# A change to a kernel

A Trainium2 kernel in Tile for eight cores. Each change is traced through the code before it is run; then its result is given, and at the end why.

## The inputs

From the reference program:

~~~python
D_MODEL = 1024
BATCH = 1
SEQ = 128
DEPTH = 2
DEC_BATCH = 1
DEC_SEQ = 256
PAST_LEN = 128
GRID_W = 64
HEAD_DIM = 64
D_ATT = D_MODEL // 2
D_CMLP = D_MODEL // 4
D_CONV = D_MODEL - D_ATT - D_CMLP
D_MIX = D_ATT + D_CMLP + D_CONV
H_ATT = D_ATT // HEAD_DIM
H_CMLP = D_CMLP // HEAD_DIM
CHUNK = 128
CONV_W = 3
NA_KH = 8
NA_KW = 16
NA_QB = 16
NA_KB = 32
D_IN = 3 * D_ATT + 2 * D_CMLP + 3 * D_CONV
D_FF = 2816
N_EXPERTS = 8
TOP_K = 2
N_MOD = 6
EPS = 1e-6
NEG_INF = -1e30
N_DENSE = (DEPTH + 1) // 2
N_MOE = DEPTH // 2
kernel_name = "hybrid_natten_gmlp_shortconv_dit_step"
_drawn_inputs = setup_float32
def setup_float32(seed: int = 0) -> dict:
    key = jax.random.key(0)
    ks = jax.random.split(key, 24)
    nrm = lambda k, shape, s: jax.random.normal(k, shape, jnp.float32) * s
    cache_shape = (DEC_BATCH, DEPTH, PAST_LEN, H_ATT, HEAD_DIM)
    return {
        'x_prompt': nrm(ks[0], (BATCH, SEQ, D_MODEL), 1.0),
        'x_sample': nrm(ks[1], (DEC_BATCH, DEC_SEQ, D_MODEL), 1.0),
        'cache_k': nrm(ks[2], cache_shape, 1.0),
        'cache_v': nrm(ks[3], cache_shape, 1.0),
        'c': nrm(ks[4], (DEC_BATCH, D_MODEL), 1.0),
        'c_ctx': nrm(ks[5], (D_MODEL,), 1.0),
        'w_ada': nrm(ks[6], (DEPTH, D_MODEL, N_MOD * D_MODEL), 0.5 * D_MODEL ** -0.5),
        'b_ada': nrm(ks[7], (DEPTH, N_MOD * D_MODEL), 0.01),
        'norm_g': 1.0 + nrm(ks[8], (DEPTH, 4, D_MODEL), 0.01),
        'w_in': nrm(ks[9], (DEPTH, D_MODEL, D_IN), D_MODEL ** -0.5),
        'w_out': nrm(ks[10], (DEPTH, D_MIX, D_MODEL), D_MIX ** -0.5),
        'rpb': nrm(ks[11], (DEPTH, H_ATT, 2 * NA_KH - 1, 2 * NA_KW - 1), 0.1),
        'g_v': 1.0 + nrm(ks[12], (DEPTH, D_CMLP), 0.01),
        'w_s': nrm(ks[13], (DEPTH, H_CMLP, CHUNK, CHUNK), CHUNK ** -0.5),
        'b_s': 1.0 + nrm(ks[14], (DEPTH, H_CMLP, CHUNK), 0.01),
        'w_conv': nrm(ks[15], (DEPTH, D_CONV, CONV_W), CONV_W ** -0.5),
        'w_ffn_gu': nrm(ks[16], (N_DENSE, D_MODEL, 2 * D_FF), D_MODEL ** -0.5),
        'w_ffn_d': nrm(ks[17], (N_DENSE, D_FF, D_MODEL), D_FF ** -0.5),
        'w_router': nrm(ks[18], (N_MOE, D_MODEL, N_EXPERTS), D_MODEL ** -0.5),
        'w_moe_gu': nrm(ks[19], (N_MOE, N_EXPERTS, D_MODEL, 2 * D_FF), D_MODEL ** -0.5),
        'w_moe_d': nrm(ks[20], (N_MOE, N_EXPERTS, D_FF, D_MODEL), D_FF ** -0.5),
    }
def setup_float32(seed=0):
    import zlib
    import numpy as np
    out = dict(_drawn_inputs(seed))
    spreads = {}
    factors = {'rpb': 200.0,
     'g_v': 141.561,
     'b_s': 200.0,
     'cache_k': 8.0,
     'cache_v': 5.527,
     'norm_g': 2.875}
    for name, (base, spread) in spreads.items():
        noise = np.random.default_rng([zlib.crc32(name.encode()), seed]).standard_normal(out[name].shape)
        drawn = base * np.exp(spread * noise) if base else spread * noise
        out[name] = __import__('jax').numpy.asarray(drawn.astype(out[name].dtype))
    for name, factor in factors.items():
        out[name] = (out[name] * factor).astype(out[name].dtype)
    return out
def setup_inputs():
    return {k: jnp.asarray(v).astype(jnp.bfloat16) for k, v in setup_float32(0).items()}
~~~

## The kernel

This version passes the check below. Parts that the changes do not touch are left out, as marked.

~~~python
import numpy as np
import ml_dtypes
import concourse.bass as bass
from concourse import mybir
BF = mybir.dt.bfloat16
F32 = mybir.dt.float32
I32 = mybir.dt.int32
ALU = mybir.AluOpType
AF = mybir.ActivationFunctionType
AX = mybir.AxisListType
GROUPS = [list(range(8))]
ALL = ("core_a", "core_b", "hbm")
PAIR = ("core_a", "core_b")
EPS = 1e-6
def input_shard_spec():
    return {
        "cache_k": (None, None, None, ALL, None),
        "cache_v": (None, None, None, ALL, None),
        "c": (None, ALL),
        "c_ctx": (ALL,),
        "w_ada": (None, ALL, None),
        "rpb": (None, ALL, None, None),
# ... lines 23 to 29 left out
def _window_mask():
    c = np.arange(64)
    start = np.clip(c - 8, 0, 48)
    valid = (c[None, :] >= start[:, None]) & (c[None, :] < start[:, None] + 16)
    m = np.where(valid, 0.0, -1e30).astype(np.float32)
    return np.tile(m, (2, 4)).astype(ml_dtypes.bfloat16)
def kernel(tc, ins, outs):
    nc = tc.nc
    V, S, G, T, SP = nc.vector, nc.scalar, nc.gpsimd, nc.tensor, nc.sync
    W = 384
    SYNC = mybir.DependencyInfo(mybir.DependencyClass.Sync, mybir.DependencyReason.DATA)
# ... lines 41 to 43 left out
    iota_d = nc.inline_tensor(np.tile(np.arange(1, W + 1), (128, 1)).astype(np.float16))
    scr = [nc.dram_tensor(f"toep{l}", [64, 7, 128], BF) for l in range(2)]
# ... lines 46 to 52 left out
    ):
        psp = [psum_main]
        def ps(shape, dt=F32):
            n = int(np.prod(shape[1:]))
            full = psp[0].tile([128, 512 if dt == F32 else 1024], dt, name="ps", tag="ps")
            v = full[: shape[0], :n]
            if len(shape) == 3:
                v = v.rearrange("p (a b) -> p a b", a=shape[1])
            elif len(shape) == 4:
                v = v.rearrange("p (a b c) -> p a b c", a=shape[1], b=shape[2])
            return v
        def kt(shape, dt, name, tag=None):
            return keep.tile(shape, dt, name=name, tag=tag or name)
# ... lines 66 to 91 left out
        def table(func):
            S.activation(dmy[:, 1:2], dmy[:, 0:1], func)
        craw = kt([128, 2], BF, "craw")
        S.dma_start(out=craw[:, 0:1], in_=ins["c_ctx"][:].rearrange("(p o) -> p o", o=1))
        table(AF.Silu)
        wada = {}
        def load_ada(l, j):
            t = ring.tile([128, 2048], BF, name="w", tag="w")
            d = SP.dma_start(out=t[:], in_=ins["w_ada"][l, :, j * 2048:(j + 1) * 2048])
            wada[l, j] = t
            return d
# ... lines 103 to 105 left out
        S.activation(csil[:], craw[:], AF.Silu)
        ident = kt([128, 128], BF, "ident")
        stg1 = kt([96, 128], BF, "stg1", tag="stg1")
        xr = kt([128, 3, 1024], BF, "xr", tag="b0")
# ... lines 110 to 112 left out
        stg2 = kt([64, 128], BF, "stg2")
        SP.dma_start(out=ident[:], in_=ident_d[:, :])
        SP.dma_start(out=stg1[:], in_=ins["b_ada"][:, :].rearrange("l (n p) -> (l n) p", p=128))
        SP.dma_start(out=stg2[:], in_=ins["norm_g"][:, :, :].rearrange("l f (n p) -> (l f n) p", p=128))
# ... lines 117 to 119 left out
        def after(dma, send):
            tc.add_manual_dep(dma.ins, send, SYNC, reason="keep the DMA engines free for the exchange")
        def load_win(l, dep, mid=lambda: None):
            t = tmp.tile([128, 8, 352], BF, name="win", tag="win", bufs=1)
            w = ins["w_in"]
            offs = [(1024, 64, 256), (1792, 32, 320), (0, 64, 0), (512, 64, 64), (1536, 32, 128), (2048, 32, 160),
                    (2304, 32, 192), (2560, 32, 224)]
            for i, (src, n, dst) in enumerate(offs):
                d = SP.dma_start(out=t[:, :, dst:dst + n],
                                 in_=w[l, :, bass.ds(pid * n + src, n)].rearrange("(k p) c -> p k c", p=128))
                if i == 0 and dep:
                    after(d, dep)
                if i == 3:
                    mid()
            return t
        def load_wout(l, dep=None, js=(0, 1, 2, 3)):
            ts = []
            w = ins["w_out"]
            for j in js:
                t = ring.tile([128, 2, 1024], BF, name="w", tag="w")
                d = SP.dma_start(out=t[0:64], in_=w[l, 128 * j:128 * j + 128, :].rearrange("(r p) n -> p r n", p=64))
                if j == js[0] and dep:
                    after(d, dep)
                SP.dma_start(out=t[64:96], in_=w[l, 512 + 64 * j:512 + 64 * j + 64, :].rearrange("(r p) n -> p r n", p=32))
                SP.dma_start(out=t[96:128], in_=w[l, 768 + 64 * j:768 + 64 * j + 64, :].rearrange("(r p) n -> p r n", p=32))
                ts.append(t)
            return ts
        moe_w = []
        ex_id = (pid % 4, 7 - pid % 4)
        fcol = (pid // 4) * 1408
        def load_moe(n, dep=None):
            gu, wd = ins["w_moe_gu"], ins["w_moe_d"]
            for i in range(n):
                j = len(moe_w)
                if j < 22:
                    e, i2 = j // 11, j % 11
                    x = bass.ds(ex_id[e], 1)
                    if j == 18:
                        t = hall[:].rearrange("p a b c -> p (a b c)")[:, 0:2048].rearrange("p (k c) -> p k c", k=8)
                    elif j == 19:
                        t = kt([128, 8, 256], BF, "wx", tag="fs")
                    else:
                        t = ring.tile([128, 8, 256], BF, name="w", tag="w")
                    if i2 < 10:
                        parts = [(0, (i2 // 2) * 256 + (i2 % 2) * 2816, 256)]
                    else:
                        parts = [(0, 1280, 128), (128, 1280 + 2816, 128)]
                    for o, c, m in parts:
                        d = SP.dma_start(out=t[:, :, o:o + m],
                                         in_=gu[0, x, :, bass.ds(fcol + c, m)].rearrange("e (k p) c -> p (e k) c", p=128))
                        if i == 0 and dep and o == 0:
                            after(d, dep)
                else:
                    t = ring.tile([128, 2, 1024], BF, name="w", tag="w")
                    j -= 22
                    if j < 10:
                        e, r = j // 5, (j % 5) * 256
                        parts = [(slice(0, 2), e, r, 256)]
                    else:
                        parts = [(slice(e, e + 1), e, 1280, 128) for e in range(2)]
                    for k, e, r, m in parts:
                        d = SP.dma_start(out=t[:, k, :], in_=wd[0, bass.ds(ex_id[e], 1), r:r + m, :].rearrange("e (k p) n -> p (e k) n", p=128))
                        if i == 0 and dep:
                            after(d, dep)
                moe_w.append(t)
        def w_up(e, f):
            if f == 10:
                t = moe_w[e * 11 + 10]
                return t[:, :, 0:128], t[:, :, 128:256]
            b, h = e * 11 + f // 2 * 2, (f % 2) * 128
            return moe_w[b][:, :, h:h + 128], moe_w[b + 1][:, :, h:h + 128]
        def w_down(e, f):
            return moe_w[32][:, e, :] if f == 10 else moe_w[22 + e * 5 + f // 2][:, f % 2, :]
        wsr = kt([128, 2, 128], BF, "wsr")
        ckr = kt([128, 2, 64], BF, "ckr")
# ... lines 195 to 208 left out
        def load_toep(l):
            for h in range(2):
                for t in range(2):
                    src = bass.AP(scr[l], (3 - 2 * t - h) * 128 + 63, [[7 * 128 - 1, 64], [128, 4], [1, 64]])
                    SP.dma_start(out=toep2[h * 64:h * 64 + 64, l, t, :].rearrange("p (a b) -> p a b", a=4), in_=src)
        def load_params_a():
            for l in range(2):
                SP.dma_start(out=scr[l][:, :, :], in_=pad[:, l])
            SP.dma_start(out=ckr[:], in_=ins["cache_k"][0, :, :, 0, :].rearrange("l t d -> t l d"))
            SP.dma_start(out=mask[:], in_=mask_d[:, :])
        def load_params_b():
            load_toep(0)
            load_ada(0, 1)
            SP.dma_start(out=wcv[:], in_=ins["w_conv"][:, :, :].rearrange("l c j -> c l j"))
            SP.dma_start(out=wsr[:], in_=ins["w_s"][:, 0].rearrange("l p q -> p l q"))
            SP.dma_start(out=gvb2[:], in_=ins["g_v"][:, :].unsqueeze(0).broadcast_to([128, 2, 32]))
            load_ada(0, 2)
            SP.dma_start(out=cv2[:], in_=ins["cache_v"][0, :, :, 0, :].rearrange("l t d -> t l d"))
            for l in range(2):
                SP.dma_start(out=bsr2[:, l, :].rearrange("p (c q) -> p c q", c=3), in_=ins["b_s"][l, 0:1, :].unsqueeze(1).broadcast_to([1, 3, 128]))
            SP.dma_start(out=xo[0:16, :], in_=ins["x_prompt"][0, bass.ds(pid * 16, 16), :])
            SP.dma_start(out=xo[16:48, :], in_=ins["x_sample"][0, bass.ds(pid * 32, 32), :])
        def load_moe_params():
            SP.dma_start(out=tri[:], in_=tri_d[:, :])
            SP.dma_start(out=iot[:], in_=iota_d[:, :])
            SP.dma_start(out=wrr[:], in_=ins["w_router"][0].rearrange("(k p) e -> p k e", p=128))
        def warm(n):
            p = ps([128, 512])
            for _ in range(n):
                T.matmul(p, lhsT=ones, rhs=wide[:], start=True, stop=True)
        with tc.collective(replica_groups=GROUPS, shared_outs=[b[:] for b in shared], sems=24) as cc:
            semi = iter(range(24))
            def send(dst, src, pat, kind="repeat"):
                sem = cc.sems[next(semi)]
                inc = cc.remote_dma_broadcast_einops(dst, src, remote_sem=sem, **{kind: pat})
                cc.wait_inc(sem, inc, acquire=[dst])
                return cc.last_trigger.ins.name
            warm(8)
            chl = kt([128, 4], BF, "chl")
            V.tensor_copy(chl[:, 0:2], csil[:])
            V.tensor_tensor(chl[:, 2:4], csil[:], chl[:, 0:2], ALU.subtract)
            mod = [kt([128, 6, 8, 2], F32, f"mod{l}") for l in range(2)]
            def ada_part(l, j, msend, off):
                p = ps([128, 16, 4])
                w = wada[l, j]
                for n in range(16):
                    T.matmul(p[:, n, :], lhsT=w[:, n * 128:(n + 1) * 128], rhs=chl[:], start=True, stop=True)
                V.tensor_reduce(msend[:, off:off + 32].rearrange("p (n s) -> p n s", s=2),
                                p.rearrange("p n (h s) -> p n s h", h=2), AX.X, ALU.add)
            def ada_sum(l, i0, i1, recv):
                n = (i1 - i0) * 16
                mv = mod[l][:, i0:i1].rearrange("p i d s -> p (i d s)")
                V.tensor_reduce(mv, recv[:].rearrange("p r f -> p f r"), AX.X, ALU.add)
                bv = bT[:, l * 48 + i0 * 8:l * 48 + i1 * 8]
                V.tensor_tensor(mod[l][:, i0:i1].rearrange("p i d s -> p (i d) s"),
                                mod[l][:, i0:i1].rearrange("p i d s -> p (i d) s"),
                                bv.unsqueeze(2).broadcast_to([128, n // 2, 2]), ALU.add)
# ... lines 266 to 275 left out
            rx = kt([128, 3], F32, "rx")
            warm(12)
            bT = kt([128, 96], F32, "bT")
            p = ps([128, 96], BF)
            T.transpose(p, stg1[:], ident[0:96, 0:96])
            V.tensor_copy(bT[:], p)
            gT = kt([128, 2, 4, 8], F32, "gT")
            p = ps([128, 64], BF)
            T.transpose(p, stg2[:], ident[0:64, 0:64])
            V.tensor_copy(gT[:].rearrange("p a b c -> p (a b c)"), p)
            identF = kt([128, 128], F32, "identF")
            V.tensor_copy(identF[:], ident[:])
            identf = identF[0:48, 0:48]
            def rsqrt_mean(out, in_, scale, n):
                t = tmp.tile([128, 3], F32, name="rsm", tag="rsm")
                V.tensor_scalar(t[:in_.shape[0], :n], in_, scale, EPS, ALU.mult, ALU.add)
                G.tensor_tensor(out, t[:in_.shape[0], :n], mhalf[:in_.shape[0], :n], ALU.pow)
# ... lines 293 to 298 left out
            def gb(l, f):
                return gT[:, l, f, :].unsqueeze(2).broadcast_to([128, 8, 2])
            V.scalar_tensor_tensor(Am[0][:], mod[0][:, 1], 1.0, gb(0, 0), ALU.add, ALU.mult)
            V.tensor_scalar(xn[:, 0, :], xr[:, 0, :], rx[:, 0:1], None, ALU.mult)
            S.activation(xn[:, 2, :], xr[:, 2, :], AF.Copy, scale=rx[:, 2:3])
            V.tensor_scalar(xn[:, 1, :], xr[:, 1, :], rx[:, 1:2], None, ALU.mult)
            warm(6)
            pxn = [ps([128, 2, 384], BF) for _ in range(3)] + [ps([128, 1, 384], BF) for _ in range(2)]
            def pxk(k):
                return pxn[k // 2][:, k % 2, :] if k < 6 else pxn[k - 3][:, 0, :]
            for t in (0, 1, 2):
                for k in range(8):
                    T.transpose(pxk(k)[:, t * 128:(t + 1) * 128], xn[:, t, k * 128:(k + 1) * 128], ident[:])
            hT0 = kt([128, 8, 384], BF, "hT0", tag="b2")
            for k in (0, 2, 1, 3, 4, 7, 5, 6):
                p = pxk(k)
                for s_, a, b in ((0, 0, 128), (1, 128, 384)):
                    if k in (2, 3, 7):
                        S.activation(hT0[:, k, a:b], p[:, a:b], AF.Identity, scale=Am[0][:, k, s_:s_ + 1], bias=mod[0][:, 0, k, s_:s_ + 1])
                    else:
                        V.tensor_scalar(hT0[:, k, a:b], p[:, a:b], Am[0][:, k, s_:s_ + 1], mod[0][:, 0, k, s_:s_ + 1], ALU.mult, ALU.add)
            table(AF.Gelu_apprx_tanh)
# ... lines 321 to 324 left out
            wrf = kt([128, 8, 8], F32, "wrf")
            xT = kt([128, 8, 48], F32, "xT")
            def trans_k(l):
                p = ps([64, 128], BF)
                T.transpose(p, ckr[:, l, :], ident[:])
                V.tensor_copy(kcT[l][:], p)
            def trans_w(l):
                p = ps([128, 128], BF)
                T.transpose(p, wsr[:, l, :], ident[:])
                V.tensor_copy(wsT[l][:], p)
            def conv_diag(l):
                for j in range(3):
                    V.tensor_scalar(dw[l][:, j, :], ident[0:32, 0:32], wcf[:, l, j:j + 1], None, ALU.mult)
            def mix_params(l):
                V.scalar_tensor_tensor(Af[l][:], mod[l][:, 4], 1.0, gb(l, 2), ALU.add, ALU.mult)
                V.tensor_tensor(Gm[l][:], mod[l][:, 2], gb(l, 1), ALU.mult)
                V.tensor_tensor(Gf[l][:], mod[l][:, 5], gb(l, 3), ALU.mult)
            def split(fn):
                for s, a, b in ((0, 0, 16), (1, 16, 48)):
                    fn(s, slice(a, b))
            def mulvec(out, in_, vec):
                split(lambda s, c: V.tensor_tensor(out[:, :, c], in_[:, :, c], vec[:, :, s:s + 1].broadcast_to([128, 8, c.stop - c.start]), ALU.mult))
            def sum_sq(src):
                sq = tmp.tile([128, 8, 48], BF, name="sq", tag="sq", bufs=1)
                S.activation(sq[:], src, AF.Square)
                pc = ps([48, 1])
                for k in range(8):
                    T.matmul(pc, lhsT=sq[:, k, :], rhs=onem[:], start=k == 0, stop=k == 7)
                return pc
            def spread(pc):
                r = tmp.tile([48, 1], F32, name="rr", tag="rr")
                rsqrt_mean(r[:], pc, 1.0, 1)
                dg = tmp.tile([48, 48], F32, name="dgr", tag="dgr")
                V.tensor_scalar(dg[:], identf, r[:], None, ALU.mult)
                pr = ps([128, 48])
                T.matmul(pr, lhsT=ones_f[:], rhs=dg[:], start=True, stop=True)
                return pr.unsqueeze(1).broadcast_to([128, 8, 48])
            def residual(y, Gvec):
                pc = sum_sq(y)
                warm(3)
                yg = tmp.tile([128, 8, 48], F32, name="e0", tag="e0")
                mulvec(yg, y, Gvec)
                r = spread(pc)
                warm(4)
                V.tensor_tensor(yg[:], yg[:], r, ALU.mult)
                V.tensor_tensor(xT[:], xT[:], yg[:], ALU.add)
            def prenorm(Avec, shvec, out, nwarm=0):
                pc = sum_sq(xT[:])
                warm(3)
                xa = tmp.tile([128, 8, 48], F32, name="e0", tag="e0")
                mulvec(xa, xT, Avec)
                r = spread(pc)
                if nwarm:
                    warm(nwarm)
                V.tensor_tensor(xa[:], xa[:], r, ALU.mult)
                split(lambda s, c: V.tensor_tensor(out[:, :, c], xa[:, :, c], shvec[:, :, s:s + 1].broadcast_to([128, 8, c.stop - c.start]), ALU.add))
            def blk(ap, off, n):
                return ap[:, off:off + n].rearrange("p (r t) -> p r t", r=8)
            nat = ((0, 16, 0, 128, 1), (16, 48, 128, 256, 131))
            def mixer(l, h, win, wo, hooks):
# ... lines 385 to 399 left out
                vmT = tmp.tile([32, 384], F32, name="vmT", tag="vmT", bufs=1)
                V.tensor_copy(vmT[:], pV[64:96])
                vT = tmp.tile([64, 384], BF, name="vT", tag="vT", bufs=1)
# ... lines 403 to 410 left out
                gvm = tmp.tile([128, 3, 32], F32, name="gvm", tag="gvm")
                kT = tmp.tile([64, 384], BF, name="kT", tag="kT", bufs=1)
                qT = tmp.tile([64, 384], BF, name="qT", tag="qT", bufs=1)
# ... lines 414 to 416 left out
                sqv = tmp.tile([128, 3, 32], F32, name="sqv", tag="sqv")
# ... lines 418 to 424 left out
                uG = tmp.tile([32, 384], F32, name="uG", tag="uG", bufs=1)
                S.activation(uG[:], pB[0:32], AF.Gelu_apprx_tanh)
                table(AF.Exp)
                cgs = tmp.tile([32, 384], F32, name="cgs", tag="cgs", bufs=1)
# ... lines 429 to 432 left out
                vr = tmp.tile([128, 3, 64], BF, name="vr", tag="vr", bufs=1)
# ... lines 434 to 443 left out
                pS = ps([128, 128])
                T.matmul(pS, lhsT=qT[:, 0:128], rhs=kT[:, 0:128], start=True, stop=True)
                jobs.append((pS, 1, [vr[:, 0, :]], 0))
                warm(2)
                P, sm, rs, dg = [], [], [], []
                rv = tmp.tile([128, 3], F32, name="rv", tag="rv")
                gvg = tmp.tile([128, 3, 32], F32, name="gvg", tag="gvg")
                for i, (pS, nk, vals, off) in enumerate(jobs):
                    nm = tmp.tile([128, 1], F32, name="nm", tag=f"nm{i}")
                    V.tensor_reduce(nm[:], pS, AX.X, ALU.max, negate=True)
                    P.append(tmp.tile([128, nk * 128], BF, name="P", tag=f"P{i}", bufs=1))
                    sm.append(tmp.tile([128, 1], F32, name="sm", tag=f"sm{i}"))
                    S.activation(P[i][:], pS, AF.Exp, bias=nm[:], accum_out=sm[i][:])
                    if i == 0:
                        st = tmp.tile([128, 3], F32, name="st", tag="st")
# ... lines 459 to 461 left out
                vmf = tmp.tile([128, 3, 32], F32, name="vmf", tag="vmf")
                G.tensor_tensor(vmf[:], gvg[:], rv[:].unsqueeze(2).broadcast_to([128, 3, 32]), ALU.mult)
                vmh = tmp.tile([128, 3, 32], BF, name="vmh", tag="vmh")
                G.tensor_copy(vmh[:], vmf[:])
                vml = tmp.tile([128, 3, 32], BF, name="vml", tag="vml")
                G.tensor_tensor(vml[:], vmf[:], vmh[:], ALU.subtract)
                pM = ps([32, 384])
                T.matmul(pM, lhsT=ones[0:1, 0:32], rhs=bsr[l], start=True, stop=False)
                warm(3)
                bgs = tmp.tile([32, 384], F32, name="bgs", tag="bgs", bufs=1)
                S.copy(bgs[:], pB[32:64])
                for i in range(3):
                    rs.append(tmp.tile([128, 1], F32, name="rs", tag=f"rs{i}"))
                    dg.append(tmp.tile([128, 128], BF, name="dg", tag=f"dg{i}", bufs=1))
                    V.reciprocal(rs[i][:], sm[i][:])
                    V.tensor_scalar(dg[i][:], ident[:], rs[i][:], None, ALU.mult)
                if l == 0:
                    V.tensor_copy(wcf[:], wcv[:])
# ... lines 480 to 483 left out
                for i, (pS, nk, vals, off) in enumerate(jobs):
                    pP = ps([128, nk, 128])
                    for j in range(nk):
                        T.matmul(pP[:, j, :], lhsT=P[i][:, j * 128:(j + 1) * 128], rhs=dg[i][:], start=True, stop=True)
                    PT.append(tmp.tile([128, nk, 128], BF, name="PT", tag=f"PT{i}", bufs=1))
                    (V.tensor_copy if i == 1 else S.copy)(PT[i][:], pP)
                for t in range(3):
                    for i, vm_ in enumerate((vmh, vml)):
                        T.matmul(pM[:, t * 128:(t + 1) * 128], lhsT=vm_[:, t, :], rhs=wsT[l][:], start=False, stop=t == 2 and i == 1)
                pY = ps([32, 384])
                for off, o, n in ((0, 0, 128), (128, 130, 256)):
                    for j in range(3):
                        T.matmul(pY[:, off:off + n], lhsT=dw[l][:, j, :], rhs=zp[:, o + j:o + j + n], start=j == 0, stop=j == 2)
                oT = tmp.tile([128, 8, 48], BF, name="oT", tag="oT", bufs=1)
# ... lines 498 to 501 left out
                pO = ps([64, 384])
                for i, (pS, nk, vals, off) in enumerate(jobs):
                    for j in range(nk):
                        T.matmul(pO[:, off:off + 128], lhsT=vals[j], rhs=PT[i][:, j, :], start=j == 0, stop=j == nk - 1)
# ... lines 506 to 510 left out
                pK = ps([128, 64], BF)
                T.transpose(pK, kT[:, 0:128], ident[0:64, 0:64])
                S.copy(kvs[:, 0:64], pK)
                S.copy(kvs[:, 64:128], vr[:, 0, :])
                warm(6)
                pY2 = ps([128, 8, 48])
                for n in range(8):
# ... lines 518 to 522 left out
            def send_f(n, fs):
                a, b = {3: (0, 4), 6: (4, 7), 7: (7, 8)}[n]
                return send(frecv[:].rearrange("p r (k t) -> p r k t", k=8)[:, :, a:b, :], fs[:, :, a:b, :], "R p S k t -> S p R k t", "rearrange")
            def reduce_f():
                pF = ps([128, 384])
                for a, b in ((0, 192), (192, 336), (336, 384)):
                    for r in range(8):
                        T.matmul(pF[:, a:b], lhsT=ident[:], rhs=frecv[:, r, a:b], start=r == 0, stop=r == 7)
                return pF.rearrange("p (k t) -> p k t", k=8)
            wts = {}
            def l0_ssr(e):
                wts["wo0"] = load_wout(0, e)
                wo0.extend(wts["wo0"])
            def l0_o(e):
# ... lines 537 to 540 left out
                for j in range(4):
                    t = ring.tile([128, 2, 704], BF, name="w", tag="w")
                    for h in range(2):
                        d = SP.dma_start(out=t[:, :, h * 352:h * 352 + 352],
                                         in_=ins["w_ffn_gu"][0, 256 * j:256 * j + 256, bass.ds(pid * 352 + h * 2816, 352)].rearrange("(k p) c -> p k c", p=128))
                        if j == 0 and h == 0:
                            after(d, e)
                    wts["wgu"].append(t)
                wfd = []
                t = ring.tile([128, 2, 1024], BF, name="w", tag="w")
                (SP.dma_start(out=t[:], in_=ins["w_ffn_d"][0, 0:256, :].rearrange("(k p) n -> p k n", p=128)))
                wfd.append(t)
                t = ring.tile([128, 2, 1024], BF, name="w", tag="w")
# ... lines 554 to 557 left out
                for k in range(8):
                    T.transpose(p[:, k, :], xo[:, k * 128:(k + 1) * 128], ident[0:48, 0:48])
                S.copy(xT[:], p)
                ada_sum(0, 2, 6, m1r)
                mix_params(0)
# ... lines 563 to 581 left out
            conv_diag(1)
            warm(7)
            aT = tmp.tile([128, 3, 384], BF, name="aTf", tag="aTf", bufs=1)
            for f in range(3):
                m = 128 if f < 2 else 96
                pg = ps([128, 8, 48])
                pu = ps([128, 8, 48])
                for k in range(8):
                    T.matmul(pg[:m], lhsT=wgu[k // 2][:, k % 2, f * 128:f * 128 + m], rhs=hall[:, :, k, :], start=k == 0, stop=k == 7)
                for k in range(8):
                    T.matmul(pu[:m], lhsT=wgu[k // 2][:, k % 2, 352 + f * 128:352 + f * 128 + m], rhs=hall[:, :, k, :], start=k == 0, stop=k == 7)
                g = tmp.tile([128, 384], F32, name="g", tag="g")
                S.activation(g[:m], pg[:m].rearrange("p a b -> p (a b)"), AF.Silu)
                V.tensor_tensor(aT[:m, f, :], g[:m], pu[:m].rearrange("p a b -> p (a b)"), ALU.mult)
            table(AF.Gelu_apprx_tanh)
            for j in range(3):
                ada_part(1, j, m2s, 32 * j)
            send(m2r[:], m2s[:], "R p f -> S p R f")
            for n in range(8):
                p = ps([128, 8, 48])
                for f in range(3):
                    m = 128 if f < 2 else 96
                    T.matmul(p, lhsT=wfd[f // 2][:m, f % 2, n * 128:(n + 1) * 128], rhs=aT[:m, f, :], start=f == 0, stop=f == 2)
                (V.tensor_copy if n % 2 else S.copy)(fs[:, :, n, :], p)
                if n in (3, 6, 7):
                    e = send_f(n, fs)
            wo1.extend(load_wout(1, e, (2, 3)))
            load_moe(3)
            ada_sum(1, 0, 6, m2r)
            V.scalar_tensor_tensor(Am[1][:], mod[1][:, 1], 1.0, gb(1, 0), ALU.add, ALU.mult)
            mix_params(1)
            warm(9)
            residual(reduce_f(), Gf[0])
            hs1 = kt([128, 8, 48], BF, "hs1")
            prenorm(Am[1], mod[1][:, 0], hs1, 16)
            e = send(hall[:], hs1[:], "R p k t -> S p R k t")
            load_moe(3, e)
            shb = kt([128, 8, 48], F32, "shb")
            ctab = kt([48, 8], F32, "ctab")
            def l1_ssr(e):
                load_moe(5, e)
            def l1_o(e):
                load_moe(8, e)
                V.tensor_copy(wrf[:, :, 0:4], wrr[:, :, 0:4])
                for j in range(4):
                    V.tensor_copy(wrf[:, :, 4 + j:5 + j], wrr[:, :, 7 - j:8 - j])
                for s_, a, b in ((0, 0, 16), (1, 16, 48)):
                    G.tensor_copy(shb[:, :, a:b], mod[1][:, 3, :, s_:s_ + 1].broadcast_to([128, 8, b - a]))
                p = ps([48, 8])
                for k in range(8):
                    T.matmul(p, lhsT=shb[:, k, :], rhs=wrf[:, k, :], start=k == 0, stop=k == 7)
                V.tensor_copy(ctab[:], p)
            mixer(1, lambda k, s: hall[:, :, k, 16:48] if s else hall[:, :, k, 0:16], win1, wo1, {"ssr": l1_ssr, "o": l1_o})
            pus = [ps([128, 512]) for i in range(3)]
            gts = [kt([128, W], F32, f"gt{i}") for i in range(3)]
# ... lines 637 to 639 left out
            xa = tmp.tile([128, 8, 48], F32, name="e0", tag="e0")
            pc = sum_sq(xT[:])
            mulvec(xa, xT, Af[1])
            pL = ps([48, 8])
            for k in range(8):
                T.matmul(pL, lhsT=xa[:, k, :], rhs=wrf[:, k, :], start=k == 0, stop=k == 7)
            warm(1)
            r = tmp.tile([48, 1], F32, name="rr", tag="rr")
            rsqrt_mean(r[:], pc, 1.0, 1)
            dg = tmp.tile([48, 48], F32, name="dgr", tag="dgr")
            V.tensor_scalar(dg[:], identf, r[:], None, ALU.mult)
            pr = ps([128, 48])
            T.matmul(pr, lhsT=ones_f[:], rhs=dg[:], start=True, stop=True)
            warm(2)
            lg = tmp.tile([48, 8], F32, name="lg", tag="lg")
            V.scalar_tensor_tensor(lg[:], pL, r[:], ctab[:], ALU.mult, ALU.add)
            top = tmp.tile([48, 8], F32, name="top", tag="top")
            V.max(top[:], lg[:])
            V.tensor_tensor(xa[:], xa[:], pr.unsqueeze(1).broadcast_to([128, 8, 48]), ALU.mult)
            nm1 = tmp.tile([48, 1], F32, name="nm1", tag="nm1")
# ... lines 660 to 662 left out
            ex = tmp.tile([48, 8], F32, name="ex", tag="ex")
# ... lines 664 to 666 left out
            p = ps([48, 1024], BF)
            for k in range(8):
                T.transpose(p[:, k * 128:(k + 1) * 128], hb[:, k, :], ident[:])
            sel = tmp.tile([48, 8], F32, name="sel", tag="sel")
            den = tmp.tile([48, 1], F32, name="den", tag="den")
            V.scalar_tensor_tensor(sel[:], lg[:], top[:, 1:2], ex[:], ALU.is_ge, ALU.mult, accum_out=den[:])
            V.reciprocal(den[:], den[:])
            for a in range(2):
                V.tensor_scalar(gsend[:, 4 * a:4 * a + 4, :], sel[:].rearrange("p (e i) -> p i e", e=2), den[:], None, ALU.mult)
            S.copy(rsend[:, 0:448], p[:, 0:448])
            V.tensor_copy(rsend[:, 448:1024], p[:, 448:1024])
            table(AF.Silu)
            warm(8)
            sem = cc.sems[next(semi)]
            inc = 0
            for b in range(3):
                inc += cc.remote_dma_broadcast_einops(grecv[:, b, :], gsend[16 * b:16 * b + 16], remote_sem=sem, rearrange="R p S f -> S (R p) f")
            cc.wait_inc(sem, inc, acquire=[grecv[:]])
            def send_rows(src):
                for b in range(3):
                    sem = cc.sems[next(semi)]
                    inc = cc.remote_dma_broadcast_einops(rows[:, b, :], src[16 * b:16 * b + 16, :], remote_sem=sem, repeat="R p f -> S (R p) f")
                    cc.wait_inc(sem, inc, acquire=[rows[:, b, :]])
            sem = cc.sems[next(semi)]
            inc = 0
            for b in range(3):
                inc += cc.remote_dma_broadcast_einops(rows[:, b, :], rsend[16 * b:16 * b + 16, :], remote_sem=sem, repeat="R p f -> S (R p) f")
            cc.wait_inc(sem, inc, acquire=[rows[:]])
            load_moe(33 - len(moe_w), cc.last_trigger.ins.name)
            for l in range(2):
                SP.dma_start(out=outs[2][0, l].rearrange("t h d -> t h d"), in_=kvr[l][:, :, 0:64])
                SP.dma_start(out=outs[3][0, l].rearrange("t h d -> t h d"), in_=kvr[l][:, :, 64:128])
            m01 = kt([128, 3, 2], BF, "m01")
            V.tensor_scalar(m01[:], grecv[:], 0.0, None, ALU.is_gt)
            pP = ps([128, 4, 2])
            for b in range(3):
                T.matmul(pP[0:1, 3, :], lhsT=ones[:, 0:1], rhs=m01[:, b, :], start=b == 0, stop=b == 2)
            for b in range(3):
                for c in range(b):
                    T.matmul(pP[:, b, :], lhsT=ones, rhs=m01[:, c, :], start=c == 0, stop=False)
                T.matmul(pP[:, b, :], lhsT=tri[:], rhs=m01[:, b, :], start=b == 0, stop=True)
            cnt = kt([1, 2], I32, "cnt")
            V.tensor_scalar(cnt[:], pP[0:1, 3, :], 1.0, None, ALU.max)
            q1 = kt([128, 3, 2], F32, "q1")
            V.scalar_tensor_tensor(q1[:], pP[:, 0:3, :], 1.0, m01[:], ALU.add, ALU.mult)
            oneh = kt([128, 2, 3, W], BF, "oneh", tag="b1")
            for e in range(2):
                for r in range(3):
                    V.tensor_scalar(oneh[:, e, r, :], iot[:], q1[:, r, e:e + 1], None, ALU.is_equal)
                if e == 0:
                    for eng in (T, S, V):
                        for x in range(2):
                            n = eng.value_load(cnt[0:1, x:x + 1], min_val=1, max_val=W)
                            eng.move_shape([eng.shape_register(x)], [[(1, n), (0, 1), (0, 1), (0, 1)]])
            def dy(eng, ap, reg):
                return ap.shape_from_register(eng.shape_register(reg))
            def copy_dy(i, out, in_, reg):
                if i % 2:
                    V.tensor_copy(dy(V, out, reg), dy(V, in_, reg))
                else:
                    S.activation(dy(S, out, reg), dy(S, in_, reg), AF.Copy)
            warm(4)
            he = [kt([128, 8, W], BF, f"he{e}", tag=("b0", "b2")[e]) for e in range(2)]
            for e in range(2):
                for k in range(8):
                    p = ps([128, W])
                    for r in range(3):
                        T.matmul(dy(T, p, e), lhsT=rows[:, r, k * 128:(k + 1) * 128], rhs=dy(T, oneh[:, e, r, :], e), start=r == 0, stop=r == 2)
                    copy_dy(k, he[e][:, k, :], p, e)
            cf = kt([1, 4], F32, "cf")
            wid = kt([1, 8], I32, "wid")
            V.tensor_copy(cf[:, 0:2], pP[0:1, 3, :])
            V.tensor_reduce(cf[:, 2:3], cf[:, 0:2], AX.X, ALU.max)
            for c in range(2):
                V.tensor_scalar(wid[:, 2 * c:2 * c + 2], cf[:, 0:2], 128.0 * (c + 1), 383.0, ALU.is_gt, ALU.mult)
                for i, m in enumerate((127.0, 255.0)):
                    V.tensor_scalar(wid[:, 4 + 2 * i + c:5 + 2 * i + c], cf[:, 2:3], 128.0 * (c + 1), m, ALU.is_gt, ALU.mult)
            V.tensor_scalar(wid[:], wid[:], 1.0, None, ALU.add)
            ohT = tmp.tile([128, 2, 3, 384], BF, name="ohT", tag="win", bufs=1)
            gf = kt([128, 3, 2], F32, "gf")
            V.tensor_copy(gf[:], grecv[:])
            def gate_map(e):
                for r in range(3):
                    S.activation(oneh[:, e, r, :], oneh[:, e, r, :], AF.Copy, scale=gf[:, r, e:e + 1])
            def slot_map(e, c):
                p = ps([128, 384], BF)
                for r in range(3):
                    T.transpose(p[:, r * 128:(r + 1) * 128], oneh[:, e, r, c * 128:(c + 1) * 128], ident[:])
                S.activation(ohT[:, e, c, :], p, AF.Copy)
            am = kt([128, 22, W], BF, "am")
            xtok = kt([48, 1024], F32, "xtok")
            for e in range(2):
                for f in range(11):
                    wg, wu = w_up(e, f)
                    i = e * 11 + f
                    pg = ps([128, W])
                    pu = pus[i % 3][:, 0:W]
                    g = gts[i % 3]
                    for k in range(8):
                        T.matmul(dy(T, pg, e), lhsT=wg[:, k, :], rhs=dy(T, he[e][:, k, :], e), start=k == 0, stop=k == 7)
                    for k in range(8):
                        T.matmul(dy(T, pu, e), lhsT=wu[:, k, :], rhs=dy(T, he[e][:, k, :], e), start=k == 0, stop=k == 7)
                    S.activation(dy(S, g[:], e), dy(S, pg, e), AF.Silu)
                    V.tensor_tensor(am[:, i, :], g[:], pu, ALU.mult)
                    if i in (1, 5):
                        gate_map(i // 5)
                    if 4 <= i < 10:
                        slot_map((i - 4) // 3, (i - 4) % 3)
                    if i == 12:
                        for h in range(2):
                            p = ps([48, 512])
                            for k in range(4):
                                T.matmul(p[:, k * 128:(k + 1) * 128], lhsT=xT[:, 4 * h + k, :], rhs=identF[:], start=True, stop=True)
                            V.tensor_copy(xtok[:, h * 512:h * 512 + 512], p)
                    if i == 17:
                        for c in range(6):
                            n = T.value_load(wid[0:1, c:c + 1], min_val=1, max_val=W)
                            T.move_shape([T.shape_register(2 + c)], [[(1, n), (0, 1), (0, 1), (0, 1)]])
                        for c in range(2):
                            n = S.value_load(wid[0:1, 6 + c:7 + c], min_val=1, max_val=W)
                            S.move_shape([S.shape_register(8 + c)], [[(1, n), (0, 1), (0, 1), (0, 1)]])
            fT = [kt([128, 8, W], BF, "fT0", tag="b0"), tmp.tile([128, 3, W], BF, name="fT1", tag="aTf", bufs=1)]
            fs2 = kt([128, 8, 8, 48], BF, "fs2", tag="fs")
            fr = kt([128, 3, 6, 128], BF, "fr", tag="b2")
            G.memset(fT[0][:], 0.0)
            G.memset(fT[1][:], 0.0)
            G.memset(fr[:], 0.0)
            def down(e, n):
                p = ps([128, W])
                for f in range(11):
                    T.matmul(dy(T, p, e), lhsT=w_down(e, f)[:, n * 128:(n + 1) * 128], rhs=dy(T, am[:, e * 11 + f, :], e), start=f == 0, stop=f == 10)
                copy_dy(0 if e else n, fT[e][:, n % 3 if e else n, :], p, e)
            def to_slots(n):
                src = (fT[0][:, n, :], fT[1][:, n % 3, :])
                pa = ps([128, 2, 128])
                pb = ps([128, 4, 128])
                for e in range(2):
                    T.matmul(pa[:, e, :], lhsT=src[e][:, 0:128], rhs=ident[:], start=True, stop=True)
                for c in (1, 2):
                    for e in range(2):
                        T.matmul(dy(T, pb[:, 2 * c - 2 + e, :], 5 + c), lhsT=src[e][:, c * 128:c * 128 + 128], rhs=dy(T, ident[:], 5 + c), start=True, stop=True)
                V.tensor_copy(fr[:, n % 3, 0:2, :], pa)
                for c in (1, 2):
                    S.activation(dy(S, fr[:, n % 3, 2 * c:2 * c + 2, :].rearrange("p a b -> p (a b)"), 7 + c),
                                 dy(S, pb[:, 2 * c - 2:2 * c, :].rearrange("p a b -> p (a b)"), 7 + c), AF.Copy)
            def to_tokens(n):
                p = ps([128, 384])
                for e in range(2):
                    T.matmul(p, lhsT=fr[:, n % 3, e, :], rhs=ohT[:, e, 0, :], start=e == 0, stop=False)
                for c in (1, 2):
                    for e in range(2):
                        T.matmul(dy(T, p, 2 * c + e), lhsT=fr[:, n % 3, 2 * c + e, :], rhs=dy(T, ohT[:, e, c, :], 2 * c + e), start=False, stop=c == 2 and e == 1)
                S.activation(fs2[:, :, n, :].rearrange("p s (b t) -> p s b t", b=3), p.rearrange("p (b s t) -> p s b t", b=3, s=8), AF.Copy)
                if n in (3, 6, 7):
                    send_f(n, fs2)
            for n in range(8):
                down(0, n)
            for n in range(8):
                down(1, n)
                if n:
                    to_slots(n - 1)
                if n > 1:
                    to_tokens(n - 2)
            to_tokens(6)
# ... lines 831 to 837 left out
            for k in range(8):
                T.transpose(p[:, k * 128:(k + 1) * 128], yb[:, k, :], ident[:])
            r = tmp.tile([48, 1], F32, name="rr", tag="rr")
            rsqrt_mean(r[:], pc, 1.0, 1)
            osend = kt([48, 1024], BF, "osend", tag="rsend")
            V.scalar_tensor_tensor(osend[:], p, r[:], xtok[:], ALU.mult, ALU.add)
            send_rows(osend)
            SP.dma_start(out=outs[0][0], in_=rows[:, 0, :])
            for b in range(2):
                (S if b else SP).dma_start(out=outs[1][0].rearrange("(r b t) d -> b r t d", r=8, b=2)[b], in_=rows[:, b + 1, :])
~~~

## The check

Each version is built for the chip and then run in the instruction-level simulator with its race detector on. The run must end, and the outputs must be finite and agree with the reference within bounds. A version can fail by a data race, a semaphore race, a deadlock, NaN or inf, wrong values, a read of memory that it has not written, or a refusal by the build. The simulator fills memory that was never written with NaN and refuses most reads of bytes that still belong to an earlier tile. Tile gives a tile its slot at its first write; tiles of one tag take their slots in the order in which the code first writes them, while other ready work may be reordered; a deadlock over slots is found when the kernel is built. The race detector takes semaphore waits and drains, with what follows from them, as order. Queue order serves between TensorE's matmuls and transposes, except in the row-tile case below; on another engine it does not order a compute instruction's write after an earlier compute instruction's read, whatever the distance. It also counts as data races, when nothing orders them, two engines on one PSUM bank and 32-partition quadrant, reads included; two matmuls from different row tiles of one tiling mode into one bank and quadrant; and two Pool instructions in which different Q7 cores both read or both write the same 16 partitions, the cores being counted from each operand's start partition. A wait on an engine's compute instruction covers its earlier compute instructions. Most reads of SBUF or PSUM bytes last written under another tensor's name are refused, padding included.

## Change 1, to the kernel above

~~~diff
--- before.py
+++ after.py
@@ -145,6 +145,7 @@
                 ts.append(t)
             return ts
         moe_w = []
+        am1w = kt([128, 2, 8, 256], BF, "am1w", tag="am1")
         ex_id = (pid % 4, 7 - pid % 4)
         fcol = (pid // 4) * 1408
         def load_moe(n, dep=None):
@@ -156,6 +157,8 @@
                     x = bass.ds(ex_id[e], 1)
                     if j == 18:
                         t = hall[:].rearrange("p a b c -> p (a b c)")[:, 0:2048].rearrange("p (k c) -> p k c", k=8)
+                    elif j in (8, 9):
+                        t = am1w[:, j - 8]
                     elif j == 19:
                         t = kt([128, 8, 256], BF, "wx", tag="fs")
                     else:
@@ -619,7 +622,7 @@
             shb = kt([128, 8, 48], F32, "shb")
             ctab = kt([48, 8], F32, "ctab")
             def l1_ssr(e):
-                load_moe(5, e)
+                load_moe(3, e)
             def l1_o(e):
                 load_moe(8, e)
                 V.tensor_copy(wrf[:, :, 0:4], wrr[:, :, 0:4])
@@ -676,7 +679,12 @@
             S.copy(rsend[:, 0:448], p[:, 0:448])
             V.tensor_copy(rsend[:, 448:1024], p[:, 448:1024])
             table(AF.Silu)
-            warm(8)
+            xtok = kt([48, 1024], F32, "xtok")
+            px = [ps([48, 512]) for _ in range(2)]
+            def xtok_t(h):
+                for k in range(4):
+                    T.matmul(px[h][:, k * 128:(k + 1) * 128], lhsT=xT[:, 4 * h + k, :], rhs=identF[:], start=True, stop=True)
+            xtok_t(0)
             sem = cc.sems[next(semi)]
             inc = 0
             for b in range(3):
@@ -725,7 +733,8 @@
                     V.tensor_copy(dy(V, out, reg), dy(V, in_, reg))
                 else:
                     S.activation(dy(S, out, reg), dy(S, in_, reg), AF.Copy)
-            warm(4)
+            xtok_t(1)
+            warm(5)
             he = [kt([128, 8, W], BF, f"he{e}", tag=("b0", "b2")[e]) for e in range(2)]
             for e in range(2):
                 for k in range(8):
@@ -733,14 +742,16 @@
                     for r in range(3):
                         T.matmul(dy(T, p, e), lhsT=rows[:, r, k * 128:(k + 1) * 128], rhs=dy(T, oneh[:, e, r, :], e), start=r == 0, stop=r == 2)
                     copy_dy(k, he[e][:, k, :], p, e)
+            for h in range(2):
+                V.tensor_copy(xtok[:, h * 512:h * 512 + 512], px[h])
             cf = kt([1, 4], F32, "cf")
-            wid = kt([1, 8], I32, "wid")
+            wid = kt([1, 5], I32, "wid")
             V.tensor_copy(cf[:, 0:2], pP[0:1, 3, :])
             V.tensor_reduce(cf[:, 2:3], cf[:, 0:2], AX.X, ALU.max)
+            V.tensor_scalar(wid[:, 0:2], cf[:, 0:2], 128.0, 127.0, ALU.is_gt, ALU.mult)
+            V.tensor_scalar(wid[:, 2:3], cf[:, 2:3], 256.0, 127.0, ALU.is_gt, ALU.mult)
             for c in range(2):
-                V.tensor_scalar(wid[:, 2 * c:2 * c + 2], cf[:, 0:2], 128.0 * (c + 1), 383.0, ALU.is_gt, ALU.mult)
-                for i, m in enumerate((127.0, 255.0)):
-                    V.tensor_scalar(wid[:, 4 + 2 * i + c:5 + 2 * i + c], cf[:, 2:3], 128.0 * (c + 1), m, ALU.is_gt, ALU.mult)
+                V.tensor_scalar(wid[:, 3 + c:4 + c], cf[:, 2:3], 128.0 * (c + 1), 255.0, ALU.is_gt, ALU.mult)
             V.tensor_scalar(wid[:], wid[:], 1.0, None, ALU.add)
             ohT = tmp.tile([128, 2, 3, 384], BF, name="ohT", tag="win", bufs=1)
             gf = kt([128, 3, 2], F32, "gf")
@@ -753,8 +764,7 @@
                 for r in range(3):
                     T.transpose(p[:, r * 128:(r + 1) * 128], oneh[:, e, r, c * 128:(c + 1) * 128], ident[:])
                 S.activation(ohT[:, e, c, :], p, AF.Copy)
-            am = kt([128, 22, W], BF, "am")
-            xtok = kt([48, 1024], F32, "xtok")
+            am = [kt([128, 11, W], BF, f"am_{e}", tag=f"am{e}") for e in range(2)]
             for e in range(2):
                 for f in range(11):
                     wg, wu = w_up(e, f)
@@ -767,24 +777,20 @@
                     for k in range(8):
                         T.matmul(dy(T, pu, e), lhsT=wu[:, k, :], rhs=dy(T, he[e][:, k, :], e), start=k == 0, stop=k == 7)
                     S.activation(dy(S, g[:], e), dy(S, pg, e), AF.Silu)
-                    V.tensor_tensor(am[:, i, :], g[:], pu, ALU.mult)
+                    V.tensor_tensor(am[e][:, f, :], g[:], pu, ALU.mult)
                     if i in (1, 5):
                         gate_map(i // 5)
                     if 4 <= i < 10:
                         slot_map((i - 4) // 3, (i - 4) % 3)
-                    if i == 12:
-                        for h in range(2):
-                            p = ps([48, 512])
-                            for k in range(4):
-                                T.matmul(p[:, k * 128:(k + 1) * 128], lhsT=xT[:, 4 * h + k, :], rhs=identF[:], start=True, stop=True)
-                            V.tensor_copy(xtok[:, h * 512:h * 512 + 512], p)
-                    if i == 17:
-                        for c in range(6):
-                            n = T.value_load(wid[0:1, c:c + 1], min_val=1, max_val=W)
-                            T.move_shape([T.shape_register(2 + c)], [[(1, n), (0, 1), (0, 1), (0, 1)]])
-                        for c in range(2):
-                            n = S.value_load(wid[0:1, 6 + c:7 + c], min_val=1, max_val=W)
-                            S.move_shape([S.shape_register(8 + c)], [[(1, n), (0, 1), (0, 1), (0, 1)]])
+                    if i in (13, 15, 17):
+                        c = (i - 13) // 2
+                        n = T.value_load(wid[0:1, c:c + 1], min_val=1, max_val=128)
+                        T.move_shape([T.shape_register(2 + c), T.shape_register(5 + c)],
+                                     [[(1, n), (0, 1), (0, 1), (0, 1)], [(1, n), (128, 3), (0, 1), (0, 1)]])
+                    if i in (14, 16):
+                        c = (i - 14) // 2
+                        n = S.value_load(wid[0:1, 3 + c:4 + c], min_val=1, max_val=W)
+                        S.move_shape([S.shape_register(8 + c)], [[(1, n), (0, 1), (0, 1), (0, 1)]])
             fT = [kt([128, 8, W], BF, "fT0", tag="b0"), tmp.tile([128, 3, W], BF, name="fT1", tag="aTf", bufs=1)]
             fs2 = kt([128, 8, 8, 48], BF, "fs2", tag="fs")
             fr = kt([128, 3, 6, 128], BF, "fr", tag="b2")
@@ -794,7 +800,7 @@
             def down(e, n):
                 p = ps([128, W])
                 for f in range(11):
-                    T.matmul(dy(T, p, e), lhsT=w_down(e, f)[:, n * 128:(n + 1) * 128], rhs=dy(T, am[:, e * 11 + f, :], e), start=f == 0, stop=f == 10)
+                    T.matmul(dy(T, p, e), lhsT=w_down(e, f)[:, n * 128:(n + 1) * 128], rhs=dy(T, am[e][:, f, :], e), start=f == 0, stop=f == 10)
                 copy_dy(0 if e else n, fT[e][:, n % 3 if e else n, :], p, e)
             def to_slots(n):
                 src = (fT[0][:, n, :], fT[1][:, n % 3, :])
@@ -804,7 +810,8 @@
                     T.matmul(pa[:, e, :], lhsT=src[e][:, 0:128], rhs=ident[:], start=True, stop=True)
                 for c in (1, 2):
                     for e in range(2):
-                        T.matmul(dy(T, pb[:, 2 * c - 2 + e, :], 5 + c), lhsT=src[e][:, c * 128:c * 128 + 128], rhs=dy(T, ident[:], 5 + c), start=True, stop=True)
+                        rg = 2 + e if c == 1 else 4
+                        T.matmul(dy(T, pb[:, 2 * c - 2 + e, :], rg), lhsT=src[e][:, c * 128:c * 128 + 128], rhs=dy(T, ident[:], rg), start=True, stop=True)
                 V.tensor_copy(fr[:, n % 3, 0:2, :], pa)
                 for c in (1, 2):
                     S.activation(dy(S, fr[:, n % 3, 2 * c:2 * c + 2, :].rearrange("p a b -> p (a b)"), 7 + c),
@@ -815,7 +822,8 @@
                     T.matmul(p, lhsT=fr[:, n % 3, e, :], rhs=ohT[:, e, 0, :], start=e == 0, stop=False)
                 for c in (1, 2):
                     for e in range(2):
-                        T.matmul(dy(T, p, 2 * c + e), lhsT=fr[:, n % 3, 2 * c + e, :], rhs=dy(T, ohT[:, e, c, :], 2 * c + e), start=False, stop=c == 2 and e == 1)
+                        rg = 5 + e if c == 1 else 7
+                        T.matmul(dy(T, p, rg), lhsT=fr[:, n % 3, 2 * c + e, :], rhs=dy(T, ohT[:, e, c, :], rg), start=False, stop=c == 2 and e == 1)
                 S.activation(fs2[:, :, n, :].rearrange("p s (b t) -> p s b t", b=3), p.rearrange("p (b s t) -> p s b t", b=3, s=8), AF.Copy)
                 if n in (3, 6, 7):
                     send_f(n, fs2)
~~~

### Trace

1. Hunks in order.
 - `am1w = kt([128, 2, 8, 256], BF, "am1w", tag="am1")`: new SBUF tile, 8192 bytes per partition, tag "am1".
 - `elif j in (8, 9): t = am1w[:, j - 8]`: up-weights 8 and 9 leave the ring.
 - `load_moe(5, e)` becomes `load_moe(3, e)` in `l1_ssr`.
 - `warm(8)` is replaced by `xtok`, two `px` PSUM tiles and `xtok_t(0)`. `warm(4)` becomes `xtok_t(1)` and `warm(5)`. The copies of `px` to `xtok` follow the `he` loop.
 - `wid` shrinks from 8 to 5 entries with new contents.
 - `am` splits into tags "am0" and "am1", 11 blocks each; its users in the up loop and `down` follow.
 - The register loads move from i == 17 to i = 13 to 17. T registers 5 to 7 get shape `[(1, n), (128, 3), ...]`.
 - `to_slots` uses registers 2+e and 4; `to_tokens` uses 5+e and 7.

2. Weights count. The calls now load 3, 3, 3 and 8: j = 0-2, 3-5, 6-8, 9-16. The last call, `load_moe(33 - len(moe_w), ...)`, loads 16 more, j = 17..32, so all 33 exist. j = 18 now goes into `hall` later than before, after mixer 1 has read it. Ring tiles fall from 31 to 29, and 15 instead of 18 are requested before the last call. Slot pressure on the ring falls.

3. Slot "am1". Does `am[1]` take the slot while `am1w` is still needed? `w_up(0, 8)` and `w_up(0, 9)` both give b = 8, so `moe_w[8]` and `moe_w[9]` are read at i = 8 and 9. `am[1]` is first written at i = 11 by `V.tensor_tensor(am[e][:, f, :], g[:], pu, ALU.mult)`. The reads need nothing from i = 11, so there is no cycle, and Tile orders the write after them. Each `am` half is 11·384·2 = 8448 bytes, more than 8192; the two sum to 16896, the size of the old `am`. The slice [128, 8, 256] fits `t[:, :, o:o + m]`.

4. `xtok` path. `xT` is last changed before these lines, by the `residual` additions in printed code or in mixer 1, and `identF` was written early. `T.matmul(px[h][:, k*128:...])` writes [48, 128] four times, covering all 512 columns; each start clears only bits, not data. `V.tensor_copy(xtok[...], px[h])` reads both halves after both were written. PSUM tiles open across the `he` loop: `px` 2, `pP` 1, `pus` up to 3 if lines 637-639 write them. That makes 6 banks of 8, leaving 2 for the rotating `p`. The pool's `bufs` is left out. T writes `px[0]`, then `px[1]`, then the `he` tiles; the V copies of `he` wait only on T, so nothing depends on a later release. The removed `warm` calls carried no data.

5. `wid`. Entries 0:2 are 1 or 128 by (count_e > 128). Entry 2 is 1 or 128 by (max > 256). Entries 3 and 4 are 1 or 256 by (max > 128) and (max > 256). All five are written before the +1 line. S registers: c = 0 loads `wid[3]` into 8, c = 1 loads `wid[4]` into 9, which equal the old `wid[6]` and `wid[7]`. T: i = 13, 15, 17 load entries 0, 1, 2 into registers 2, 3, 4 and, as three blocks, into 5, 6, 7. `max_val=128` holds for these values.

6. `to_tokens`. Register 5+e with n = 128 covers columns 0..127, 128..255 and 256..383: all 384, in bounds. With n = 1 it covers columns 0, 128 and 256. These are added into a `p` whose 384 columns were opened by the e = 0, c = 0 matmul. When an expert has no slot in chunk c, `ohT[:, e, c, :]` is zero there, since `iot` matches no `q1`; the product is zero for finite `fr`. For c = 2 register 7 is the full width whenever either expert exceeds 256. The values are right.

7. `to_slots`, c = 1. The writes are `T.matmul(dy(T, pb[:, 2 * c - 2 + e, :], rg), ...)` with `rg = 2 + e`. So `pb[:, 0]` gets 128 columns only if expert 0's count exceeds 128, else one; `pb[:, 1]` likewise by its own count. The read is `S.activation(dy(S, fr[...], 7 + c), dy(S, pb[:, 2*c-2:2*c, :]..., 7 + c), AF.Copy)`, register 8, set by the maximum of both. Do the two widths agree?
 - Both at most 128: register 8 is 1, and S reads column 0, written.
 - Both above 128: S reads 256, T wrote 128 + 128.
 - Counts such as 150 and 90: register 8 is 256. T wrote columns 0..127 and column 128 only. S reads columns 129..255 of `pb`, which no instruction wrote.
 - Counts 90 and 150: T wrote column 0 and 128..255; S reads 1..127 unwritten.
 The old code used register 6 (from max > 128) for both experts, so both blocks had the width that S read.

8. `to_slots`, c = 2. Both experts use register 4 (max > 256), matching register 9. This half is consistent.

9. What lies under the unwritten columns? `pb = ps([128, 4, 128])` is a fresh tile in the "ps" tag each call and has no memset, unlike `fT` and `fr`. The slot held an earlier PSUM tile, so the bytes belong to that tile, and the simulator refuses such a read. The stale values would be multiplied by zero in `ohT`, so wrong values would not be the first symptom.

10. Does a mixed pair occur? There are 384 tokens with two choices each: 768 assignments over 8 experts, mean 96, and 192 per pair (pid % 4, 7 - pid % 4). Only four distinct pairs exist. A mixed pair needs one expert above 128 and its partner at or below it. `b_s` is scaled by 200, so mixer outputs are dominated by positive-mean gelu terms shared by all tokens, and `ctab` adds a shift common to a stream. Router logits therefore carry a per-expert offset that spreads counts well around 96, and some expert above 128 is likely. Its partner would also have to exceed 128 for the pair to be unmixed, which takes more than 256 of the 768; for every heavy expert this is improbable. The exact counts cannot be had from the page.

11. Remaining places. T has registers 2 to 7 loaded by i = 17, before the first `to_slots`. `down` reads `am[e][:, f, :]`, fully written in all 384 columns. `T.move_shape` takes lists, and the old calls already passed one-element lists. The GPSIMD memsets are unchanged.

12. Weighing. The ring, the "am1" slot, `xtok` and the token-side registers close. The fault is step 7: the PSUM block of the lighter expert is written one column wide while ScalarE reads both blocks at full width. It is met in the first `to_slots(0)` on any core whose pair is mixed. The forecast is a refused read of bytes still belonging to an earlier tile; the residual doubt is whether the drawn routing gives a mixed pair.

Verdict before the run: it reads memory that it has not written, or goes out of bounds (chance of passing: 12 in 100).

### Result

The version read memory that it had not written, or went out of bounds.

~~~text
concourse.bass_interp.WorkerFailure: Worker process crashed during simulation: 1 (exit code 1), 2 (exit code 1), 5 (exit code 1), 6 (exit code 1)
Worker 1 raised RuntimeError: Attempt to read data for psum tensor ps_2474 (id: 166) accessed memory that's potentially conflicting with
- ps_1477 (line 57, id: 99)
- ps_2382 (line 57, id: 158)
~~~

## Trying a fix

Step 7 found it: likely `pb` is `ps_2474`, its unwritten columns still held by `ps_1477` and `ps_2382`. Failing workers 1, 5 and 2, 6 share expert pairs. TensorE's block width must follow the pair's maximum, as register 8 does; widening writes keeps `to_tokens` narrow per expert.

~~~diff
--- before.py
+++ after.py
@@ -746,11 +746,11 @@
                 V.tensor_copy(xtok[:, h * 512:h * 512 + 512], px[h])
             cf = kt([1, 4], F32, "cf")
-            wid = kt([1, 5], I32, "wid")
+            wid = kt([1, 6], I32, "wid")
             V.tensor_copy(cf[:, 0:2], pP[0:1, 3, :])
             V.tensor_reduce(cf[:, 2:3], cf[:, 0:2], AX.X, ALU.max)
             V.tensor_scalar(wid[:, 0:2], cf[:, 0:2], 128.0, 127.0, ALU.is_gt, ALU.mult)
-            V.tensor_scalar(wid[:, 2:3], cf[:, 2:3], 256.0, 127.0, ALU.is_gt, ALU.mult)
             for c in range(2):
-                V.tensor_scalar(wid[:, 3 + c:4 + c], cf[:, 2:3], 128.0 * (c + 1), 255.0, ALU.is_gt, ALU.mult)
+                V.tensor_scalar(wid[:, 2 + c:3 + c], cf[:, 2:3], 128.0 * (c + 1), 127.0, ALU.is_gt, ALU.mult)
+                V.tensor_scalar(wid[:, 4 + c:5 + c], cf[:, 2:3], 128.0 * (c + 1), 255.0, ALU.is_gt, ALU.mult)
             V.tensor_scalar(wid[:], wid[:], 1.0, None, ALU.add)
             ohT = tmp.tile([128, 2, 3, 384], BF, name="ohT", tag="win", bufs=1)
@@ -783,12 +783,14 @@
                     if 4 <= i < 10:
                         slot_map((i - 4) // 3, (i - 4) % 3)
-                    if i in (13, 15, 17):
+                    if i in (13, 15, 17, 19):
                         c = (i - 13) // 2
                         n = T.value_load(wid[0:1, c:c + 1], min_val=1, max_val=128)
-                        T.move_shape([T.shape_register(2 + c), T.shape_register(5 + c)],
-                                     [[(1, n), (0, 1), (0, 1), (0, 1)], [(1, n), (128, 3), (0, 1), (0, 1)]])
+                        if c > 1:
+                            T.move_shape([T.shape_register(c)], [[(1, n), (0, 1), (0, 1), (0, 1)]])
+                        if c != 2:
+                            T.move_shape([T.shape_register(5 + min(c, 2))], [[(1, n), (128, 3), (0, 1), (0, 1)]])
                     if i in (14, 16):
                         c = (i - 14) // 2
-                        n = S.value_load(wid[0:1, 3 + c:4 + c], min_val=1, max_val=W)
+                        n = S.value_load(wid[0:1, 4 + c:5 + c], min_val=1, max_val=W)
                         S.move_shape([S.shape_register(8 + c)], [[(1, n), (0, 1), (0, 1), (0, 1)]])
             fT = [kt([128, 8, W], BF, "fT0", tag="b0"), tmp.tile([128, 3, W], BF, name="fT1", tag="aTf", bufs=1)]
@@ -811,5 +813,5 @@
                 for c in (1, 2):
                     for e in range(2):
-                        rg = 2 + e if c == 1 else 4
+                        rg = 1 + c
                         T.matmul(dy(T, pb[:, 2 * c - 2 + e, :], rg), lhsT=src[e][:, c * 128:c * 128 + 128], rhs=dy(T, ident[:], rg), start=True, stop=True)
                 V.tensor_copy(fr[:, n % 3, 0:2, :], pa)
~~~

Both blocks of a chunk now take the width of the heavier expert, so ScalarE's 256 columns are all written, and its one column otherwise. Registers 5 to 7 keep their old values. New risks are one more `wid` entry and a TensorE load at `i == 19`, still before the first `to_slots`; there are fewer TensorE loads than in the passing kernel. The three-block registers in `to_tokens` might hide a second fault, but their bounds and zero contributions hold. Chance of passing: 85 in 100.

The patched version passed the check.

The pass confirms that giving both blocks of a chunk the heavier expert's width ends the refused read, which is a cure; the patched version was not run on a chip. "must follow the pair's maximum" is too strong: ScalarE's reads could instead have followed each expert's count. Given up are the per-expert widths of the c = 1 writes in `to_slots` and one saved TensorE load. The other hunks were not tested alone.

## Why change 1 failed

The rule is the simulator's, from the check and the message: most reads of bytes that still belong to an earlier tile are refused. Before the change, one maximum sized both the c = 1 writes and ScalarE's read of them. By the code, a chip would likely get right values: the stale columns meet zero rows of `ohT`, and `ps` tiles printed here leave finite values. Not run on a chip.

The trace in hindsight. The forecast was right, and by the right cause. Step 7 decided it, comparing the per-expert write widths with the read width taken from the maximum; step 9 named the refusal correctly. Step 10 rested on a guess about routing, and step 4 on the left-out pool size and mixer. The result all but settles step 12's doubt: workers 1, 2, 5 and 6 fail, and by `ex_id` these hold the pairs (0, 7) and (1, 6), so mixed pairs very likely occur there. Step 10's wider claim about every heavy expert stays open. The patched version's pass also supports, in the simulator, the closings of steps 3, 4 and 6, whose lines it keeps.

To carry over. When runtime shape registers are regrouped, tabulate for each tile the written and read width under every mix of counts, unequal ones included. A maximum over experts on the read side need not match per-expert widths on the write side.
